# A change to a kernel

A Trainium2 kernel in Tile. Each change is traced through the code before it is run; then its result is given, and at the end why.

## The inputs

From the reference program:

~~~python
D_MODEL = 1024
BATCH = 1
SEQ = 1024
DEPTH = 2
A_HEAD_DIM = 64
A_Q_HEADS = 8
A_KV_HEADS = 2
WINDOW = 128
ROPE_THETA = 10000.0
B_HEADS = 4
B_HEAD_DIM = 128
B_CONV = 4
B_CHUNK = 64
LRU_WIDTH = D_MODEL
LRU_BLOCKS = 4
LRU_CONV = 4
LRU_C = 8.0
D_FF = 4 * D_MODEL
A_Q_W = A_Q_HEADS * A_HEAD_DIM
A_KV_W = A_KV_HEADS * A_HEAD_DIM
B_W = B_HEADS * B_HEAD_DIM
HYB_SPLITS = (A_Q_W, A_KV_W, A_KV_W, 3 * B_W, B_W, B_HEADS, B_HEADS)
HYB_PROJ = A_Q_W + 2 * A_KV_W + 4 * B_W + 2 * B_HEADS
MIX_W = A_Q_W + B_W
N_HYB = (DEPTH + 1) // 2
N_REC = DEPTH // 2
DN_ALPHA = (2 * DEPTH) ** 0.25
DN_BETA = (8 * DEPTH) ** -0.25
LN_EPS = 1e-5
NORM_EPS = 1e-6
kernel_name = 'hybrid_swa_deltanet_rglru_deepnorm_trunk'
~~~

The reference program's inputs, by name, type and shape:

~~~text
x: float32 [1, 1024, 1024]
hyb_w_in: float32 [1, 1024, 2824]
hyb_sinks: float32 [1, 8]
hyb_conv_w: float32 [1, 4, 1536]
hyb_a_log: float32 [1, 4]
hyb_dt_bias: float32 [1, 4]
hyb_norm_w: float32 [1, 128]
hyb_w_out: float32 [1, 1024, 1024]
rec_w_in: float32 [1, 1024, 2048]
rec_conv_w: float32 [1, 4, 1024]
rec_conv_b: float32 [1, 1024]
rec_w_a: float32 [1, 4, 256, 256]
rec_b_a: float32 [1, 1024]
rec_w_x: float32 [1, 4, 256, 256]
rec_b_x: float32 [1, 1024]
rec_lambda: float32 [1, 1024]
rec_w_out: float32 [1, 1024, 1024]
ln1_g: float32 [2, 1024]
ln1_b: float32 [2, 1024]
mlp_w1: float32 [2, 1024, 4096]
mlp_w2: float32 [2, 4096, 1024]
ln2_g: float32 [2, 1024]
ln2_b: float32 [2, 1024]
~~~

## The kernel

This version passes the check below. Parts that the changes do not touch are left out, as marked.

~~~python
from contextlib import ExitStack
import numpy as np
import concourse.bass as bass
from concourse import mybir
from concourse._compat import with_exitstack
F32 = mybir.dt.float32
F32R = mybir.dt.float32r
I32 = mybir.dt.int32
AF = mybir.ActivationFunctionType
ALU = mybir.AluOpType
AX = mybir.AxisListType
PSUM = bass.MemoryType.PSUM
P = 128
D = 1024
T = 1024
CH = 512
# ... lines 17 to 35 stand in the diff
    V, G, S, PE = nc.vector, nc.gpsimd, nc.scalar, nc.tensor
    cpool = ctx.enter_context(tc.tile_pool(name="cpool", bufs=1))
    gpool = ctx.enter_context(tc.tile_pool(name="gpool", bufs=14))
    wpool = ctx.enter_context(tc.tile_pool(name="wpool", bufs=2))
    tpool = ctx.enter_context(tc.tile_pool(name="tpool", bufs=14))
    pmm = ctx.enter_context(tc.tile_pool(name="pmm", bufs=4, space=PSUM))
    pmx = ctx.enter_context(tc.tile_pool(name="pmx", bufs=4, space=PSUM))
    dpool = ctx.enter_context(tc.tile_pool(name="dpool", bufs=1, space=bass.MemoryType.DRAM))
    uid = [0]
    def nm(s):
        uid[0] += 1
        return f"{s}_{uid[0]}"
    def gran(dt=F32):
# ... lines 49 to 54 stand in the diff
        return pmm.tile([P, 512], F32, tag="mm", name=nm("mm"))
    def mx_ps():
        return pmx.tile([P, 512], F32, tag="mx", name=nm("mx"))
    def v4(a):
        return a.rearrange("p (a b) -> p a b", a=4)
    def bc_last(a, n):
# ... lines 61 to 78 stand in the diff
    nsink, nexpa, rcs, rcn, hba, hbx = (kc[:, a:a + n] for a, n in
                                         ((0, 8), (8, 4), (12, 8), (20, 8), (28, 8), (36, 8)))
    V.tensor_scalar(nsink, W["sinks"], -1.0, None, ALU.mult)
    S.activation(nexpa, W["alog"], AF.Exp)
    V.tensor_scalar(nexpa, nexpa, -1.0, None, ALU.mult)
    V.tensor_scalar(hba, W["rba"], 0.5, None, ALU.mult)
    V.tensor_scalar(hbx, W["rbx"], 0.5, None, ALU.mult)
    scp = {}
    def softplus(o, x, n):
        t = cpool.tile([P, 6, 16], F32, name=nm("spt"), tag="spt")[:, :, :n]
        ab, e, d, z, z2, p = (t[:, i, :] for i in range(6))
        V.scalar_tensor_tensor(ab, x, -1.0, x, ALU.mult, ALU.max)
        S.activation(e, ab, AF.Exp, scale=-1.0)
        V.tensor_scalar(d, e, 2.0, None, ALU.add)
# ... lines 93 to 96 left out
        for k in (15, 13, 11, 9, 7, 5, 3):
            V.scalar_tensor_tensor(p, p, 1.0 / k, z2, ALU.add, ALU.mult)
        V.scalar_tensor_tensor(p, p, 1.0, z, ALU.add, ALU.mult)
        V.tensor_scalar(ab, x, 0.0, None, ALU.max)
        V.scalar_tensor_tensor(o, p, 2.0, ab, ALU.mult, ALU.add)
    def rsqrt(w, x, t, scale=1.0):
        V.tensor_scalar(w.bitcast(I32), x.bitcast(I32), -0.5, RSQRT_MAGIC, ALU.mult, ALU.add)
        c = 1.0
        for _ in range(3):
# ... lines 106 to 110 left out
            V.scalar_tensor_tensor(w, t, 3.0 * c * c, w, ALU.subtract, ALU.mult)
            c = -2.0 * c * c * c
        V.tensor_scalar(w, w, scale / c, None, ALU.mult)
    nlam = kc[:, 44:52]
    V.tensor_scalar(nlam, W["lam"], -1.0, None, ALU.mult)
    softplus(rcs, nlam, 8)
    V.tensor_scalar(rcn, rcs, 4.0, None, ALU.mult)
    V.tensor_scalar(rcs, rcs, -4.0, None, ALU.mult)
    wcount = [0]
    def wblock(src, n=1024):
        st = wpool.tile([P, 1024], F32, tag="ws", name=nm("ws"), bufs=3)[:, :n]
        nc.sync.dma_start(st, src)
# ... lines 123 to 128 stand in the diff
            S.copy(h, st)
        if wcount[0] % 4 == 0:
            G.tensor_tensor(l, st, h, ALU.subtract)
# ... lines 132 to 160 stand in the diff
                              I["xT"][:, 2 * k2:2 * k2 + 2, c * CH:(c + 1) * CH])
            for j in range(2):
# ... lines 163 to 178 stand in the diff
                for t in range(NT):
# ... lines 180 to 186 stand in the diff
        nc.scalar.dma_start(t[:, :1024], I["ln"][2 * which:2 * which + 1, :].to_broadcast([P, 1024]))
        nc.scalar.dma_start(t[:, 1024:], I["ln"][2 * which + 1:2 * which + 2, :].to_broadcast([P, 1024]))
        return t
    def layernorm(v, g, yT, n):
        st = cpool.tile([P, 24], F32, tag="lns", name=nm("lns"), bufs=4)
# ... lines 192 to 194 left out
        V.tensor_scalar(st[:, 14:15], st[:, 13:14], LN_EPS, None, ALU.add)
        rsqrt(st[:, 15:16], st[:, 14:15], st[:, 16:17])
        V.scalar_tensor_tensor(v, v, st[:, 12:13], g[:, :1024], ALU.subtract, ALU.mult)
        V.scalar_tensor_tensor(v, v, st[:, 15:16], g[:, 1024:], ALU.mult, ALU.add)
        if yT is not None:
            for q in range(2):
                ps = mx_ps()
                for k in range(4):
                    f = (4 * q + k) * P
                    PE.transpose(ps[:, k * P:(k + 1) * P], v[:, f:f + P], ident)
                h, l = yT.quad(q, n)
                split_ps(h, l, v4(ps))
    def ytile(yg, n):
        return yg[n // 2][:, (n % 2) * 1024:(n % 2 + 1) * 1024]
    def mlp(layer, c, yT, yg):
        w1, w2 = I[f"w1_{layer}"], I[f"w2_{layer}"]
        for e in range(8):
# ... lines 212 to 221 stand in the diff
                sh.append(h)
                sl.append(l)
                yield
            for half in range(2):
                ps = [mm_ps() for _ in range(NT)]
                for p in range(2):
                    wh, wl = wblock(w2[(e * 2 + half) * 2 + p])
                    for j in range(2):
                        f = 2 * p + j
                        for n in range(NT):
                            a, b = n * P, (n + 1) * P
                            mm3(ps[n], sh[f][:, a:b], sl[f][:, a:b], wh[:, j * 512:(j + 1) * 512],
                                wl[:, j * 512:(j + 1) * 512], f == 0, f == 3)
                    if p == 1:
                        for n in range(NT):
                            y = ytile(yg, n)[:, half * 512:(half + 1) * 512]
                            if e == 0:
# ... lines 239 to 276 stand in the diff
        xv = x.rearrange("p (h d) -> p h d", d=32)
        av = a.rearrange("p (h d) -> p h d", d=32)
        bv = b.rearrange("p (h d) -> p h d", d=32)
        G.tensor_tensor(av, xv, cs, ALU.mult)
        V.tensor_tensor(bv, xv, sn, ALU.mult)
# ... lines 282 to 293 stand in the diff
        qT = a
# ... lines 295 to 305 stand in the diff
        mx, nmx, den, es = (sc[:, i * 8:(i + 1) * 8] for i in range(4))
        yield
        pm = []
        for gp in range(2):
            ps = [mx_ps().rearrange("p (g k) -> p g k", g=2) for _ in range(2)]
            for g2 in range(2):
                g = 2 * gp + g2
                for i, (kk, _) in enumerate(keys):
                    for h in range(2):
# ... lines 315 to 321 stand in the diff
                                           ALU.add, ALU.max, mx[:, i:i + 1])
                pm.append(pt)
        V.scalar_tensor_tensor(nmx, mx, -0.125, nsink, ALU.mult, ALU.min)
        V.tensor_tensor(es, W["sinks"], nmx, ALU.add)
        S.activation(es, es, AF.Exp)
        yield
        for m in range(4):
            for g2 in range(2):
                i = 2 * (2 * (m // 2) + g2) + m % 2
                S.activation(pm[m][:, g2, :w], pm[m][:, g2, :w], AF.Exp, bias=nmx[:, i:i + 1], scale=0.125,
                             accum_out=den[:, i:i + 1])
# ... lines 333 to 366 stand in the diff
    def delta_scalars(c, st):
        t = cpool.tile([P, 5, 4, NT], F32, tag="dsc", name=nm("dsc"), bufs=2)
        bl = st["ba"][:, :, 0:4].rearrange("p n h -> p h n")
        al = st["ba"][:, :, 4:8].rearrange("p n h -> p h n")
        beta, g, eG, et, el = (t[:, i] for i in range(5))
        S.activation(beta, bl, AF.Tanh, scale=0.5)
        V.tensor_scalar(beta, beta, 0.5, 0.5, ALU.mult, ALU.add)
        V.tensor_tensor(g, al, bc_last(W["dt"], NT), ALU.add)
        gf = g.rearrange("p h n -> p (h n)")
        softplus(gf, gf, 16)
        V.tensor_tensor(g, g, bc_last(nexpa, NT), ALU.mult)
        ps = mx_ps()
        for i, m in enumerate((U, M1, ones)):
            PE.matmul(ps[:, i * 16:(i + 1) * 16], m, gf, start=True, stop=True)
        S.activation(t[:, 2:5].rearrange("p a h n -> p (a h n)"), ps[:, :48], AF.Exp)
        st["beta"], st["g"], st["eG"], st["et"], st["el"] = beta, g, eG, et, el
# ... lines 383 to 390 stand in the diff
        else:
            G.tensor_scalar(y, raw[:, 0:512], wt(0), bias, ALU.mult, ALU.add)
        G.tensor_tensor(y, y, tmp, ALU.add)
        for j in range(2, 4):
            V.scalar_tensor_tensor(y, raw[:, j:j + 512], wt(j), y, ALU.mult, ALU.add)
    def head_front(c, h, x, d):
        for j, name in enumerate("kqv"):
            ps = proj_fm(I["hin_fm"][h * 4 + j], x)
            i = h * 3 + j
            raw = t2w()
            if c == 0:
                G.memset(raw[:, 0:3], 0.0)
            else:
                G.tensor_copy(raw[:, 0:3], halo[:, i, :])
# ... lines 405 to 413 stand in the diff
            yield
    def head_mid(c, h, st, d, oT, x):
        k, q, vv = d["k"], d["q"], d["v"]
        beta, g, eG, et, el, neG = (st[n][:, h, :] for n in ("beta", "g", "eG", "et", "el", "neG"))
# ... lines 418 to 493 stand in the diff
        for n in range(NT):
            a = slice(n * P, (n + 1) * P)
            pt = mx_ps()
            first = c == 0 and n == 0
            R = sv[:, a]
            if not first:
                PE.matmul(pt[:, 0:P], k[:, a], Sh, start=True, stop=True)
                PE.matmul(pt[:, P:2 * P], q[:, a], Sh, start=True, stop=True)
                V.scalar_tensor_tensor(R, pt[:, 0:P], neG[:, n:n + 1], R, ALU.mult, ALU.add)
                S.activation(O[:, a], pt[:, P:2 * P], AF.Copy, scale=eG[:, n:n + 1])
            PE.matmul(pt[:, 2 * P:3 * P], X[:, a], R, start=True, stop=True)
            S.activation(vt[:, a], pt[:, 2 * P:3 * P], AF.Copy, scale=bb[:, n:n + 1])
            PE.matmul(pt[:, 0:P], kt[:, a], vt[:, a], start=True, stop=True)
            PE.matmul(pt[:, 3 * P:], QK[:, a], vt[:, a], start=True, stop=True)
            if first:
                V.tensor_copy(Sh, pt[:, 0:P])
                V.tensor_copy(O[:, a], pt[:, 3 * P:])
            else:
                V.scalar_tensor_tensor(Sh, Sh, el[:, n:n + 1], pt[:, 0:P], ALU.mult, ALU.add)
# ... lines 513 to 519 stand in the diff
        for n in range(NT):
            a = slice(n * P, (n + 1) * P)
            S.activation(M[:, a], O[:, a], AF.Square, accum_out=sso[:, n:n + 1])
        rq = rho[:, 4:8]
        V.tensor_tensor(v2, sso, rq, ALU.mult)
        V.tensor_tensor(v2, v2, rq, ALU.mult)
        V.tensor_scalar(v2, v2, 1.0 / (128.0 * 128.0), EPS, ALU.mult, ALU.add)
        rsqrt(rs, v2, tmp[:, 0:4], scale=0.5 * 128.0 ** -0.5)
        V.tensor_tensor(rs, rs, rq, ALU.mult)
        G.tensor_tensor(v4(O), v4(O), bc_last(rs, P), ALU.mult)
        ps = mx_ps()
        for n in range(NT):
            a = slice(n * P, (n + 1) * P)
            PE.transpose(ps[:, a], O[:, a], ident)
        V.scalar_tensor_tensor(z, ps, W["nw"], z, ALU.mult, ALU.mult)
        S.copy(oT.h(4 + h), z)
        V.tensor_tensor(oT.l(4 + h), z, oT.h(4 + h), ALU.subtract)
        yield
    rhalo = cpool.tile([P, 8, 3], F32, name="rhalo")
    rlast = cpool.tile([P, 8], F32, name="rlast")
    def rec_block(c, b, x, hT):
        xc, xch, xcl = [], [], []
        for j in range(2):
            i = 2 * b + j
            ps = proj_fm(I["rin"][4 * b + j], x)
            raw = t2w()
            if c == 0:
                G.memset(raw[:, 0:3], 0.0)
            else:
                G.tensor_copy(raw[:, 0:3], rhalo[:, i, :])
            S.copy(raw[:, 3:515], ps)
            if c == 0:
# ... lines 552 to 560 stand in the diff
            xch.append(h)
            xcl.append(l)
            yield
        wh, wl = wblock(I["rg"][b])
        whv = wh.rearrange("p (g k c) -> p g k c", g=2, k=2)
        wlv = wl.rearrange("p (g k c) -> p g k c", g=2, k=2)
        for j in range(2):
            i = 2 * b + j
            gp = []
            for g in range(2):
# ... lines 571 to 574 left out
                gp.append(ps)
            r, a = t2(), t2()
            S.activation(r, gp[0], AF.Tanh, bias=hba[:, i:i + 1], scale=0.5)
            iv = t2()
            S.activation(iv, gp[1], AF.Tanh, bias=hbx[:, i:i + 1], scale=0.5)
            S.activation(a, r, AF.Exp, bias=rcs[:, i:i + 1], scale=rcs[:, i:i + 1])
            S.activation(r, r, AF.Tanh, bias=rcn[:, i:i + 1], scale=rcn[:, i:i + 1])
# ... lines 582 to 592 left out
            yield
            ps = proj_fm(I["rin"][4 * b + 2 + j], x)
            g2 = t2()
            S.activation(g2, ps, AF.Square)
            V.scalar_tensor_tensor(g2, g2, 1.0 / GELU_C, ps, ALU.add, ALU.mult)
            S.activation(g2, g2, AF.Tanh, scale=GELU_C * GELU_S)
            V.scalar_tensor_tensor(g2, g2, 1.0, ps, ALU.add, ALU.mult)
            V.scalar_tensor_tensor(g2, g2, 0.5, hh, ALU.mult, ALU.mult)
            S.copy(hT.h(i), g2)
            V.tensor_tensor(hT.l(i), g2, hT.h(i), ALU.subtract)
            yield
    def run(gen):
        for _ in gen:
            pass
    def weave(main, side, n_main, n_side):
        done = 0
        for i, _ in enumerate(main):
            want = (i + 1) * n_side / n_main
            while side is not None and done < want:
                if next(side, "end") == "end":
                    side = None
# ... lines 614 to 653 stand in the diff
            y = ytile(yg, n)
            layernorm(y, g, yT, n)
# ... lines 656 to 687 stand in the diff
def _tm(w, width):
    k, n = w.shape
    return np.ascontiguousarray(
        w.reshape(k // 256, 2, P, n // width, width).transpose(3, 0, 2, 1, 4).reshape(-1, P, 2 * width))
def _layout(inputs):
    a = {k: np.asarray(v) for k, v in inputs.items()}
    r = {}
    x = a["x"][0]
    r["x"] = np.ascontiguousarray(x)
    r["xT"] = np.ascontiguousarray(x.T.reshape(KT, P, T).transpose(1, 0, 2))
    w = a["hyb_w_in"][0]
    qc = np.array([(kv * 4 + g) * 64 + d for g in range(4) for kv in range(2) for d in range(64)])
    r["hin_q"] = _tm(w[:, qc], 512)
    r["hin_kv"] = _tm(np.concatenate([w[:, 512:768], w[:, 2816:2824]], axis=1), 264)
    qkv = w[:, 768:2304]
    cols, taps = [], []
    for h in range(4):
        for off in (512, 0, 1024):
            cols.append(768 + off + h * P + np.arange(P))
            taps.append(off + h * P + np.arange(P))
        cols.append(2304 + h * P + np.arange(P))
# ... lines 709 to 726 left out
    def put(name, v):
        o, n = SM[name]
        sm[:, o:o + n] = v
# ... lines 730 to 733 left out
    put("hcw", a["hyb_conv_w"][0][:, np.concatenate(taps)].reshape(4, 12, P).transpose(2, 1, 0).reshape(P, 48))
    put("rcw", a["rec_conv_w"][0].reshape(4, 8, P).transpose(2, 1, 0).reshape(P, 32))
    for n, k in (("rcb", "rec_conv_b"), ("rba", "rec_b_a"), ("rbx", "rec_b_x"), ("lam", "rec_lambda")):
        put(n, a[k][0].reshape(8, P).T)
    r["small"] = sm
    r["consts"] = _consts()
    return r
def _consts():
    c = np.zeros((P, CM_W), np.float32)
    i = np.arange(P)
    def put(name, v):
        o, n = CM[name]
        c[:, o:o + n] = v
    put("ident", np.eye(P))
    put("U", i[:, None] <= i[None, :])
    put("M1", i[:, None] > i[None, :])
    q, k = i[:, None], i[None, :]
    put("amask", np.concatenate([np.where(k > q, 0.0, NEG), np.where(k <= q, 0.0, NEG)], axis=1))
    half = 32
    f = np.float32
    inv = f(10000.0) ** (-np.arange(half, dtype=f) / f(half))
# ... lines 755 to 763 stand in the diff
    import concourse.tile as _tile
    from concourse.bass_utils import run_bass_kernel_spmd as _run
    nc = _bacc.Bacc("TRN2", target_bir_lowering=False, num_devices=1)
    arrays = _layout(inputs)
    aps = {k: nc.dram_tensor(k, v.shape, mybir.dt.from_np(v.dtype), kind="ExternalInput").ap()
           for k, v in arrays.items()}
    out = nc.dram_tensor("out", (T, D), F32, kind="ExternalOutput").ap()
# ... lines 771 to 773 left out
    return r.results[0]["out"].reshape(1, T, D)
~~~

## The check

Each version is built for the chip and then run in the instruction-level simulator with its race detector on. The run must end, and the outputs must be finite and agree with the reference within bounds. A version can fail by a data race, a semaphore race, a deadlock, NaN or inf, wrong values, a read of memory that it has not written, or a refusal by the build. The simulator fills memory that was never written with NaN and refuses most reads of bytes that still belong to an earlier tile. Tile gives a tile its slot at its first write; tiles of one tag take their slots in the order in which the code first writes them, while other ready work may be reordered; a deadlock over slots is found when the kernel is built.

## Change 1, to the kernel above

~~~diff
--- before.py
+++ after.py
@@ -17,19 +17,22 @@
 NT = CH // P
 KT = D // P
 ALPHA = 4 ** 0.25
+LEAD = 40
+LAG = 3
 LN_EPS = 1e-5
 EPS = 1e-6
 NEG = -1.0e30
 RSQRT_MAGIC = 1597463007.0
 GELU_C = 0.044715
 GELU_S = 0.7978845608028654
-LEVELS = (1, 2, 4, 8, 16, 32, 64)
+LEVELS = (2, 4, 8, 16)
 SM = dict(sinks=(0, 8), alog=(8, 4), dt=(12, 4), nw=(16, 1), hcw=(17, 48), rcw=(65, 32), rcb=(97, 8),
           rba=(105, 8), rbx=(113, 8), lam=(121, 8))
 SM_W = 129
-CM = dict(ident=(0, 128), U=(128, 128), M1=(256, 128), amask=(384, 256), cos=(640, 256), sin=(896, 256))
-CM_LVL = 1152
-CM_W = CM_LVL + len(LEVELS) * 128
+CM = dict(ident=(0, 128), U=(128, 128), M1=(256, 128), amask=(384, 256), cos=(640, 256), sin=(896, 256),
+          blk=(1152, 128), nm1=(1280, 32), eye=(1312, 32))
+CM_LVL = 1344
+CM_W = CM_LVL + len(LEVELS) * 32
 @with_exitstack
 def trunk(ctx: ExitStack, tc, I, out):
     nc = tc.nc
@@ -49,6 +52,8 @@
         return gpool.tile([P, 2048], dt, tag="g", name=nm("g"))
     def t2(dt=F32):
         return tpool.tile([P, 516], dt, tag="t", name=nm("t"))[:, :512]
+    def s2t(dt=F32):
+        return tpool.tile([P, 516], dt, tag="s", name=nm("s"), bufs=10)[:, :512]
     def t2w():
         return tpool.tile([P, 516], F32, tag="t", name=nm("t"))
     def mm_ps():
@@ -61,18 +66,14 @@
         return a.unsqueeze(2).to_broadcast([P, a.shape[1], n])
     def bc_mid(a, n):
         return a.unsqueeze(1).to_broadcast([P, n, a.shape[1]])
-    csb = cpool.tile([P, CM_LVL], F32, name="csb")
-    nc.scalar.dma_start(csb, I["consts"][:, :CM_LVL])
-    lst = gran()[:, :CM_W - CM_LVL]
-    nc.scalar.dma_start(lst, I["consts"][:, CM_LVL:])
-    lsb = cpool.tile([P, CM_W - CM_LVL], mybir.dt.bfloat16, name="lsb")
-    V.tensor_copy(lsb, lst)
+    csb = cpool.tile([P, CM_W], F32, name="csb")
+    nc.scalar.dma_start(csb, I["consts"])
     sm = cpool.tile([P, SM_W], F32, name="sm")
     nc.scalar.dma_start(sm, I["small"])
     C = {k: csb[:, o:o + n] for k, (o, n) in CM.items()}
     W = {k: sm[:, o:o + n] for k, (o, n) in SM.items()}
     ident, U, M1 = C["ident"], C["U"], C["M1"]
-    lvl = {b: lsb[:, i * 128:(i + 1) * 128] for i, b in enumerate(LEVELS)}
+    lvl = {b: csb[:, CM_LVL + i * 32:CM_LVL + (i + 1) * 32] for i, b in enumerate(LEVELS)}
     ones = cpool.tile([P, P], F32, name="ones")
     G.memset(ones, 1.0)
     kc = cpool.tile([P, 64], F32, name="kc")
@@ -123,6 +124,7 @@
         h = wpool.tile([P, 1024], F32R, tag="wh", name=nm("wh"))[:, :n]
         l = wpool.tile([P, 1024], F32R, tag="wl", name=nm("wl"))[:, :n]
         wcount[0] += 1
+        unit()
         if wcount[0] % 3 == 0:
             V.tensor_copy(h, st)
         else:
@@ -132,29 +134,34 @@
         else:
             V.tensor_tensor(l, st, h, ALU.subtract)
         return h, l
+    NOSYNC = mybir.DependencyInfo(mybir.DependencyClass.NoSync, mybir.DependencyReason.SCHED_ONLY)
+    dense = dict(last=None, prev=None)
+    def unit():
+        dense["prev"] = dense["last"]
     def mm3(ps, lh, ll, rh, rl, start, stop):
-        PE.matmul(ps, lh, rh, start=start, stop=False)
+        first = PE.matmul(ps, lh, rh, start=start, stop=False)
+        if dense["prev"] is not None:
+            tc.add_manual_dep(first.ins, dense["prev"].ins.name, NOSYNC, reason="dense order")
         PE.matmul(ps, lh, rl, start=False, stop=False)
-        PE.matmul(ps, ll, rh, start=False, stop=stop)
+        dense["last"] = PE.matmul(ps, ll, rh, start=False, stop=stop)
     class ActT:
         def __init__(self):
-            self.hg = [gran(F32R) for _ in range(2)]
-            self.lg = [gran(F32R) for _ in range(2)]
-        def _v(self, g, k, a, b):
-            return g[k // 4].rearrange("p (k t) -> p k t", k=4)[:, k % 4, a:b]
+            self.g = {}
+        def _g(self, hl, q):
+            if (hl, q) not in self.g:
+                self.g[hl, q] = gran(F32R)
+            return self.g[hl, q].rearrange("p (k t) -> p k t", k=4)
         def h(self, k, a=0, b=CH):
-            return self._v(self.hg, k, a, b)
+            return self._g("h", k // 4)[:, k % 4, a:b]
         def l(self, k, a=0, b=CH):
-            return self._v(self.lg, k, a, b)
+            return self._g("l", k // 4)[:, k % 4, a:b]
         def quad(self, q, n):
             a, b = n * P, (n + 1) * P
-            return (self.hg[q].rearrange("p (k t) -> p k t", k=4)[:, :, a:b],
-                    self.lg[q].rearrange("p (k t) -> p k t", k=4)[:, :, a:b])
+            return self._g("h", q)[:, :, a:b], self._g("l", q)[:, :, a:b]
     def split_ps(h, l, ps):
         S.copy(h, ps)
         V.tensor_tensor(l, ps, h, ALU.subtract)
-    def load_xT(c):
-        x = ActT()
+    def load_xT(c, x):
         for k2 in range(KT // 2):
             st = wpool.tile([P, 1024], F32, tag="ws", name=nm("ws"), bufs=3)[:, :1024]
             nc.sync.dma_start(st.rearrange("p (k t) -> p k t", k=2),
@@ -163,16 +170,18 @@
                 k = 2 * k2 + j
                 S.copy(x.h(k), st[:, j * 512:(j + 1) * 512])
                 V.tensor_tensor(x.l(k), st[:, j * 512:(j + 1) * 512], x.h(k), ALU.subtract)
-        return x
+            yield
     def proj_fm(src, x):
         wh, wl = wblock(src)
         ps = mm_ps()
         for k in range(KT):
             mm3(ps, wh[:, k * P:(k + 1) * P], wl[:, k * P:(k + 1) * P], x.h(k), x.l(k), k == 0, k == KT - 1)
         return ps
-    def proj_tm(srcs, x, n, nk=KT):
+    def proj_tm(srcs, x, n, nk=KT, pre=None):
         ps = [mm_ps() for _ in range(NT)]
         for k2, src in enumerate(srcs):
+            if pre is not None:
+                next(pre, None)
             wh, wl = wblock(src, 2 * n)
             for j in range(2):
                 k = 2 * k2 + j
@@ -180,7 +189,7 @@
                     a, b = t * P, (t + 1) * P
                     mm3(ps[t][:, :n], x.h(k, a, b), x.l(k, a, b), wh[:, j * n:(j + 1) * n],
                         wl[:, j * n:(j + 1) * n], k == 0, k == nk - 1)
-            yield ps
+        return ps
     gb = {}
     def load_gb(which):
         t = gran()
@@ -212,10 +221,9 @@
             sh, sl = [], []
             for f in range(4):
                 ps = proj_fm(w1[e * 4 + f], yT)
-                r = tpool.tile([P, 512], F32, tag="r", name=nm("r"), bufs=2)
+                r = s2t()
                 S.activation(r, ps, AF.Relu)
-                h = tpool.tile([P, 512], F32R, tag="sh", name=nm("sh"), bufs=4)
-                l = tpool.tile([P, 512], F32R, tag="sl", name=nm("sl"), bufs=4)
+                h, l = s2t(F32R), s2t(F32R)
                 S.activation(h, r, AF.Square)
                 G.tensor_tensor(r, r, r, ALU.mult)
                 V.tensor_tensor(l, r, h, ALU.subtract)
@@ -239,38 +247,41 @@
                                 V.scalar_tensor_tensor(y, y, ALPHA, ps[n], ALU.mult, ALU.add)
                             else:
                                 V.tensor_tensor(y, y, ps[n], ALU.add)
-                    yield
-    def out_proj(w, oT, resid, g, yT):
+                yield
+    def out_proj(w, oT, resid, g, yT, res):
         yg = [gran() for _ in range(2)]
+        res["yg"] = yg
         for n in range(NT):
             nc.scalar.dma_start(ytile(yg, n), resid(n))
         for half in range(2):
-            for ps in proj_tm([w[half * 4 + i] for i in range(4)], oT, 512):
-                yield
+            ps = proj_tm([w[half * 4 + i] for i in range(4)], oT, 512)
             for n in range(NT):
                 y = ytile(yg, n)[:, half * 512:(half + 1) * 512]
                 V.scalar_tensor_tensor(y, y, ALPHA, ps[n], ALU.mult, ALU.add)
+            yield
         for n in range(NT):
             layernorm(ytile(yg, n), g, yT, n)
-        out_proj.yg = yg
+            yield
     att = dict(kT=None, v=None)
-    def attn_proj(c, x, st):
-        for ps in proj_tm([I["hin_q"][i] for i in range(4)], x, 512):
-            yield
-        st["q"] = []
-        for n in range(NT):
-            q = t2()
-            S.copy(q, ps[n])
-            st["q"].append(q)
-        for ps in proj_tm([I["hin_kv"][i] for i in range(4)], x, 264):
-            yield
+    def q_proj(c, x, st):
+        ps = proj_tm([I["hin_q"][i] for i in range(4)], x, 512)
+        qg = gran()
+        st["q"] = [qg[:, n * 512:(n + 1) * 512] for n in range(NT)]
+        for n in range(NT):
+            S.copy(st["q"][n], ps[n])
+        yield
+    def kv_proj(c, x, st, pre):
+        ps = proj_tm([I["hin_kv"][i] for i in range(4)], x, 264, pre=pre)
         st["ba"] = cpool.tile([P, NT, 8], F32, tag="ba", name=nm("ba"), bufs=2)
-        st["kv"] = []
-        for n in range(NT):
-            kv = cpool.tile([P, 256], F32, tag="kv", name=nm("kv"), bufs=5)
-            S.copy(kv, ps[n][:, :256])
+        st["k"] = cpool.tile([P, NT, P], F32, tag="kraw", name=nm("kraw"))
+        st["v"] = []
+        for n in range(NT):
+            v = cpool.tile([P, P], F32, tag="vraw", name=nm("vraw"), bufs=5)
+            S.copy(st["k"][:, n, :], ps[n][:, :128])
+            S.copy(v, ps[n][:, 128:256])
             S.copy(st["ba"][:, n, :], ps[n][:, 256:264])
-            st["kv"].append(kv)
+            st["v"].append(v)
+        yield
     def rope(x, nh, t, a, b):
         cs = C["cos"].rearrange("p (t d) -> p t d", t=8)[:, t, :].unsqueeze(1).to_broadcast([P, 2 * nh, 32])
         sn = C["sin"].rearrange("p (t d) -> p t d", t=8)[:, t, :].unsqueeze(1).to_broadcast([P, 2 * nh, 32])
@@ -282,12 +293,15 @@
         x4, a4, b4 = (z.rearrange("p (h s d) -> p h s d", s=2, d=32) for z in (x, a, b))
         V.tensor_tensor(x4[:, :, 0, :], a4[:, :, 0, :], b4[:, :, 1, :], ALU.subtract)
         V.tensor_tensor(x4[:, :, 1, :], a4[:, :, 1, :], b4[:, :, 0, :], ALU.add)
-    def attn_block(c, n, st, oT):
+    def bass_gh(a, m):
+        v = a.rearrange("p (gp g h) -> p gp g h", gp=2, g=2)
+        return v[:, m // 2, :, m % 2]
+    def attn_block(c, n, st, oT, tl):
         t = c * NT + n
-        q, kv = st["q"][n], st["kv"][n]
-        a, b = t2(), t2()
+        q, kr, vr = st["q"][n], st["k"][:, n, :], st["v"][n]
+        a, b = tl(), tl()
         rope(q, 8, t, a, b)
-        rope(kv[:, :128], 2, t, a[:, :128], b[:, :128])
+        rope(kr, 2, t, a[:, :128], b[:, :128])
         ps = mx_ps()
         for g in range(4):
             PE.transpose(ps[:, g * P:(g + 1) * P], q[:, g * P:(g + 1) * P], ident)
@@ -295,11 +309,11 @@
         S.copy(qT, ps)
         kT = cpool.tile([P, P], F32, tag="kT", name=nm("kT"), bufs=3)
         ps = mx_ps()
-        PE.transpose(ps[:, :P], kv[:, :128], ident)
+        PE.transpose(ps[:, :P], kr, ident)
         V.tensor_copy(kT, ps[:, :P])
         pk, pv = att["kT"], att["v"]
-        keys = ([(pk, pv)] if pk is not None else []) + [(kT, kv)]
-        att["kT"], att["v"] = kT, kv
+        keys = ([(pk, pv)] if pk is not None else []) + [(kT, vr)]
+        att["kT"], att["v"] = kT, vr
         k0 = 2 - len(keys)
         w = len(keys) * P
         sc = cpool.tile([P, 40], F32, tag="asc", name=nm("asc"), bufs=2)
@@ -315,7 +329,7 @@
                         PE.matmul(ps[h][:, g2, i * P:(i + 1) * P], qT[h * 64:(h + 1) * 64, g * P:(g + 1) * P],
                                   kk[h * 64:(h + 1) * 64, :], start=True, stop=True)
             for h in range(2):
-                pt = t2().rearrange("p (g k) -> p g k", g=2)
+                pt = tl().rearrange("p (g k) -> p g k", g=2)
                 for g2 in range(2):
                     i = 2 * (2 * gp + g2) + h
                     V.tensor_tensor_reduce(pt[:, g2, :w], ps[h][:, g2, :w], C["amask"][:, k0 * P:], 1.0, NEG,
@@ -333,34 +347,21 @@
         V.tensor_tensor(den, den, es, ALU.add)
         V.reciprocal(den, den)
         yield
+        for m in range(4):
+            r = bass_gh(den, m).unsqueeze(2).to_broadcast([P, 2, w])
+            G.tensor_tensor(pm[m][:, :, :w], pm[m][:, :, :w], r, ALU.mult)
         po = mx_ps()
-        for m in range(4):
-            ps = mx_ps()
-            for g2 in range(2):
-                for i in range(len(keys)):
-                    j = 2 * g2 + i
-                    PE.transpose(ps[:, j * P:(j + 1) * P], pm[m][:, g2, i * P:(i + 1) * P], ident)
-            pT = pm[m].rearrange("p h k -> p (h k)")
-            cp = S.copy if m % 2 else V.tensor_copy
-            if len(keys) == 2:
-                cp(pT, ps)
-            else:
-                cp(pT[:, 0:P], ps[:, 0:P])
-                cp(pT[:, 2 * P:3 * P], ps[:, 2 * P:3 * P])
-            for g2 in range(2):
-                hd = 2 * (2 * (m // 2) + g2) + m % 2
-                for i, (_, vv) in enumerate(keys):
-                    j = 2 * g2 + i
-                    PE.matmul(po[:, hd * 64:(hd + 1) * 64], pT[:, j * P:(j + 1) * P],
-                              vv[:, P + (m % 2) * 64:P + (m % 2 + 1) * 64], start=(i == 0), stop=(i == len(keys) - 1))
-        o = q
-        V.tensor_tensor(o.rearrange("p (h d) -> p h d", d=64), po.rearrange("p (h d) -> p h d", d=64),
-                        bc_last(den, 64), ALU.mult)
-        ps = mx_ps()
-        for g in range(4):
-            PE.transpose(ps[:, g * P:(g + 1) * P], o[:, g * P:(g + 1) * P], ident)
+        for i, (_, vv) in enumerate(keys):
+            for h in range(2):
+                ps = mx_ps()
+                for g in range(4):
+                    PE.transpose(ps[:, g * P:(g + 1) * P], pm[2 * (g // 2) + h][:, g % 2, i * P:(i + 1) * P], ident)
+                pT = tl()
+                (S.copy if h else V.tensor_copy)(pT, ps)
+                PE.matmul(po[h * 64:(h + 1) * 64, :], vv[:, h * 64:(h + 1) * 64], pT, start=(i == 0),
+                          stop=(i == len(keys) - 1))
         h, l = oT.quad(0, n)
-        split_ps(h, l, v4(ps))
+        split_ps(h, l, v4(po))
         yield
     halo = cpool.tile([P, 12, 3], F32, name="halo")
     Sst = [cpool.tile([P, P], F32, name=f"S{h}") for h in range(4)]
@@ -383,8 +384,7 @@
         neG = cpool.tile([P, 4, NT], F32, tag="neG", name=nm("neG"), bufs=2)
         V.tensor_scalar(neG, eG, -1.0, None, ALU.mult)
         st["neG"] = neG
-    def conv4(raw, y, wt, bias=None):
-        tmp = t2()
+    def conv4(raw, y, tmp, wt, bias=None):
         G.tensor_scalar(tmp, raw[:, 1:513], wt(1), None, ALU.mult)
         if bias is None:
             G.tensor_scalar(y, raw[:, 0:512], wt(0), None, ALU.mult)
@@ -405,9 +405,8 @@
             S.copy(raw[:, 3:515], ps)
             if c == 0:
                 G.tensor_copy(halo[:, i, :], raw[:, 512:515])
-            y = t2()
-            conv4(raw, y, lambda k: W["hcw"][:, i * 4 + k:i * 4 + k + 1])
-            u = t2()
+            y, u = t2(), t2()
+            conv4(raw, y, u, lambda k: W["hcw"][:, i * 4 + k:i * 4 + k + 1])
             S.activation(u, y, AF.Tanh, scale=0.5)
             V.scalar_tensor_tensor(u, u, 1.0, y, ALU.add, ALU.mult)
             d[name] = u
@@ -418,76 +417,106 @@
         sc = cpool.tile([P, 64], F32, tag="hsc", name=nm("hsc"), bufs=2)
         s2, rho, tmp = sc[:, 0:8], sc[:, 8:16], sc[:, 16:24]
         sh, bb, sso, v2, rs = (sc[:, 24 + 4 * i:28 + 4 * i] for i in range(5))
-        ps = mx_ps()
+        XC = t2()
+        Bc, Xc, Tc, Mc = (XC[:, i * P:(i + 1) * P] for i in range(4))
+        kt = t2()
         for i, u in enumerate((k, q)):
-            sq = t2()
-            S.activation(sq, u, AF.Square)
+            ps = mx_ps()
             for n in range(NT):
-                PE.matmul(ps[:, 4 * i + n:4 * i + n + 1], sq[:, n * P:(n + 1) * P], ones[:, 0:1], start=True, stop=True)
-        V.tensor_scalar(s2, ps[:, :8], 4.0 * EPS, None, ALU.add)
+                PE.transpose(ps[:, n * P:(n + 1) * P], u[:, n * P:(n + 1) * P], ident)
+            if i == 0:
+                V.tensor_tensor(v4(kt), v4(ps), bc_last(et, P), ALU.mult)
+            for n in range(NT):
+                S.activation(XC[:, n * P:(n + 1) * P], ps[:, n * P:(n + 1) * P], AF.Square,
+                             accum_out=s2[:, 4 * i + n:4 * i + n + 1])
+        V.tensor_scalar(s2, s2, 4.0 * EPS, None, ALU.add)
         rsqrt(rho, s2, tmp)
         V.scalar_tensor_tensor(sh, s2[:, 0:4], 0.5, rho[:, 0:4], ALU.mult, ALU.mult)
         V.tensor_tensor(bb, rho[:, 0:4], rho[:, 0:4], ALU.mult)
         V.tensor_tensor(bb, bb, beta, ALU.mult)
         yield
-        ps = mx_ps()
-        for n in range(NT):
-            PE.transpose(ps[:, n * P:(n + 1) * P], k[:, n * P:(n + 1) * P], ident)
-        kt = t2()
-        V.tensor_tensor(v4(kt), v4(ps), bc_last(et, P), ALU.mult)
+        E = t2()
+        G.tensor_tensor(v4(E), bc_mid(U, 4), bc_last(g, P), ALU.mult)
+        ps = mx_ps()
+        PE.matmul(ps, M1, E, start=True, stop=True)
+        S.activation(E, ps, AF.Exp)
+        pk = mx_ps()
+        for n in range(NT):
+            PE.matmul(pk[:, n * P:(n + 1) * P], k[:, n * P:(n + 1) * P], k[:, n * P:(n + 1) * P], start=True, stop=True)
+        pq = mx_ps()
+        for n in range(NT):
+            PE.matmul(pq[:, n * P:(n + 1) * P], k[:, n * P:(n + 1) * P], q[:, n * P:(n + 1) * P], start=True, stop=True)
+        yield
+        QK = t2()
+        V.tensor_tensor(QK, pq, E, ALU.mult)
+        G.tensor_tensor(v4(QK), v4(QK), bc_mid(U, 4), ALU.mult)
+        B = E
+        for n in range(NT):
+            a = slice(n * P, (n + 1) * P)
+            V.scalar_tensor_tensor(B[:, a], pk[:, a], bb[:, n:n + 1], E[:, a], ALU.mult, ALU.mult)
         ps = mx_ps()
         for n in range(NT):
             PE.transpose(ps[:, n * P:(n + 1) * P], vv[:, n * P:(n + 1) * P], ident)
         sv = vv
         V.tensor_tensor(v4(sv), v4(ps), bc_last(sh, P), ALU.mult)
-        E = t2()
-        G.tensor_tensor(v4(E), bc_mid(U, 4), bc_last(g, P), ALU.mult)
-        ps = mx_ps()
-        PE.matmul(ps, M1, E, start=True, stop=True)
-        S.activation(E, ps, AF.Exp)
-        G.tensor_tensor(v4(E), v4(E), bc_mid(U, 4), ALU.mult)
-        yield
-        pq = mx_ps()
-        for n in range(NT):
-            PE.matmul(pq[:, n * P:(n + 1) * P], k[:, n * P:(n + 1) * P], q[:, n * P:(n + 1) * P], start=True, stop=True)
-        QK = t2()
-        V.tensor_tensor(QK, pq, E, ALU.mult)
-        pk = mx_ps()
-        for n in range(NT):
-            PE.matmul(pk[:, n * P:(n + 1) * P], k[:, n * P:(n + 1) * P], k[:, n * P:(n + 1) * P], start=True, stop=True)
-        G.tensor_tensor(v4(E), v4(E), bc_last(bb, P), ALU.mult)
-        B = E
-        V.tensor_tensor(B, pk, E, ALU.mult)
-        yield
-        ps = mx_ps()
-        for n in range(NT):
-            PE.transpose(ps[:, n * P:(n + 1) * P], B[:, n * P:(n + 1) * P], ident)
-        M, X, Tm = t2(), t2(), t2()
-        V.tensor_tensor(v4(M), v4(ps), bc_mid(lvl[1], 4), ALU.mult)
-        G.tensor_tensor(v4(Tm), bc_mid(ident, 4), v4(M), ALU.subtract)
-        ps = mx_ps()
-        for n in range(NT):
-            PE.transpose(ps[:, n * P:(n + 1) * P], Tm[:, n * P:(n + 1) * P], ident)
-        V.tensor_copy(X, ps)
-        yield
-        for b in LEVELS[1:]:
+        yield
+        Bcv, Xcv, Tcv, Mcv = (z.rearrange("p (n c) -> p n c", n=4) for z in (Bc, Xc, Tc, Mc))
+        Bv = v4(B)
+        grp = [slice(32 * i, 32 * i + 32) for i in range(4)]
+        for i in range(4):
+            (S.copy if i % 2 else G.tensor_copy)(Bcv[grp[i]], Bv[grp[i], :, grp[i]])
+        V.tensor_tensor(Xcv, Bcv, bc_mid(C["nm1"], 4), ALU.mult)
+        V.tensor_tensor(Xcv, Xcv, bc_mid(C["eye"], 4), ALU.add)
+        V.transpose(Tc, Xc)
+        for b in LEVELS:
             ps = mx_ps()
             for n in range(NT):
-                a = slice(n * P, (n + 1) * P)
-                PE.matmul(ps[:, a], B[:, a], Tm[:, a], start=True, stop=True)
-            V.tensor_tensor(v4(M), v4(ps), bc_mid(lvl[b], 4), ALU.mult)
-            p3 = mx_ps()
+                for i in range(4):
+                    PE.matmul(ps[grp[i], n * 32:n * 32 + 32], Bcv[grp[i], n, :], Tcv[grp[i], n, :], start=True, stop=True)
+            V.tensor_tensor(Mcv, ps[:, :P].rearrange("p (n c) -> p n c", n=4), bc_mid(lvl[b], 4), ALU.mult)
             for n in range(NT):
-                a = slice(n * P, (n + 1) * P)
-                PE.matmul(p3[:, a], M[:, a], X[:, a], start=True, stop=True)
-            if b != LEVELS[-1]:
-                p2 = mx_ps()
-                for n in range(NT):
-                    a = slice(n * P, (n + 1) * P)
-                    PE.matmul(p2[:, a], X[:, a], M[:, a], start=True, stop=True)
-                V.tensor_tensor(Tm, Tm, p2, ALU.subtract)
-            V.tensor_tensor(X, X, p3, ALU.subtract)
-            yield
+                for i in range(4):
+                    PE.matmul(ps[grp[i], P + n * 32:P + n * 32 + 32], Mcv[grp[i], n, :], Xcv[grp[i], n, :], start=True,
+                              stop=True)
+            V.tensor_tensor(Xc, Xc, ps[:, P:2 * P], ALU.subtract)
+            V.transpose(Tc, Xc)
+            yield
+        X = t2()
+        Xv = v4(X)
+        V.tensor_tensor(X.rearrange("p (n b c) -> p n b c", n=4, b=4), Xcv.unsqueeze(2).to_broadcast([P, 4, 4, 32]),
+                        C["blk"].rearrange("p (b c) -> p b c", b=4).unsqueeze(1).to_broadcast([P, 4, 4, 32]), ALU.mult)
+        ps = mx_ps()
+        psv = ps[:, :P].rearrange("p (n c) -> p n c", n=4)
+        for e in (0, 2):
+            for n in range(NT):
+                PE.matmul(psv[grp[e + 1], n, :], Bv[grp[e], n, grp[e + 1]], Tcv[grp[e], n, :], start=True, stop=True)
+        V.tensor_copy(Mcv[grp[1]], psv[grp[1]])
+        S.copy(Mcv[grp[3]], psv[grp[3]])
+        for e in (0, 2):
+            for n in range(NT):
+                PE.matmul(ps[grp[e], P + n * 32:P + n * 32 + 32], Mcv[grp[e + 1], n, :], Xcv[grp[e + 1], n, :], start=True,
+                          stop=True)
+        ps2v = ps[:, P:2 * P].rearrange("p (n c) -> p n c", n=4)
+        V.tensor_scalar(Xv[grp[0], :, grp[1]], ps2v[grp[0]], -1.0, None, ALU.mult)
+        S.activation(Xv[grp[2], :, grp[3]], ps2v[grp[2]], AF.Copy, scale=-1.0)
+        yield
+        TT = t2()
+        Tq = TT[0:64, 0:256].rearrange("p (n c) -> p n c", n=4)
+        Mq = TT[64:128, 0:256].rearrange("p (n c) -> p n c", n=4)
+        ps = mx_ps()
+        for n in range(NT):
+            PE.transpose(ps[0:64, n * 64:n * 64 + 64], Xv[0:64, n, 0:64], ident[0:64, 0:64])
+        V.tensor_copy(TT[0:64, 0:256], ps[0:64, 0:256])
+        ps = mx_ps()
+        for n in range(NT):
+            PE.matmul(ps[64:128, n * 64:n * 64 + 64], Bv[0:64, n, 64:128], Tq[:, n, :], start=True, stop=True)
+        V.tensor_copy(TT[64:128, 0:256], ps[64:128, 0:256])
+        ps = mx_ps()
+        for n in range(NT):
+            PE.matmul(ps[0:64, n * 64:n * 64 + 64], Mq[:, n, :], Xv[64:128, n, 64:128], start=True, stop=True)
+        V.tensor_scalar(Xv[0:64, :, 64:128], ps[0:64, 0:256].rearrange("p (n c) -> p n c", n=4), -1.0, None, ALU.mult)
+        yield
+        M, Tm = XC, E
         vt = M
         O = Tm
         Sh = Sst[h]
@@ -513,7 +542,7 @@
                 V.tensor_tensor(O[:, a], O[:, a], pt[:, 3 * P:], ALU.add)
             yield
         ps = proj_fm(I["hin_fm"][h * 4 + 3], x)
-        z = t2()
+        z = TT
         S.activation(z, ps, AF.Tanh, scale=0.5)
         V.scalar_tensor_tensor(z, z, 1.0, ps, ALU.add, ALU.mult)
         yield
@@ -552,9 +581,10 @@
                 G.tensor_copy(rhalo[:, i, :], raw[:, 512:515])
             y = t2()
             wt = lambda k: W["rcw"][:, i * 4 + k:i * 4 + k + 1]
-            conv4(raw, y, wt, W["rcb"][:, i:i + 1])
             h = t2(F32R)
             l = t2(F32R)
+            tmp = t2()
+            conv4(raw, y, tmp, wt, W["rcb"][:, i:i + 1])
             S.copy(h, y)
             V.tensor_tensor(l, y, h, ALU.subtract)
             xc.append(y)
@@ -614,40 +644,36 @@
                 done += 1
         if side is not None:
             run(side)
-    def hybrid(c, x, oT, st):
-        yield from attn_proj(c, x, st)
-        delta_scalars(c, st)
+    def heads(c, st, x, oT, fill):
         d = [dict() for _ in range(4)]
-        f = head_front(c, 0, x, d[0])
-        for n in range(NT):
-            for _ in attn_block(c, n, st, oT):
-                yield
-            if n > 0 and next(f, "end") != "end":
-                yield
-        yield from f
+        yield from head_front(c, 0, x, d[0])
         for h in range(4):
             f = head_front(c, h + 1, x, d[h + 1]) if h < 3 else iter(())
             for i, _ in enumerate(head_mid(c, h, st, d[h], oT, x)):
                 yield
                 if i >= 2 and i % 3 == 0 and next(f, "end") != "end":
                     yield
+                if next(fill, "end") != "end":
+                    yield
             yield from f
-    N_HYB = 8 + 4 + 16 + 16 + 4 * 17
-    N_MLP = 64
-    N_REC = 4 * 6
-    y2 = [dpool.tile([CH, D], F32, name=f"y2_{c}", tag=f"y2_{c}") for c in range(2)]
-    xT = [load_xT(0), None]
-    st = [dict(), dict()]
-    oT = [ActT(), None]
-    hyA = hybrid(0, xT[0], oT[0], st[0])
-    run(hyA)
-    xT[1] = load_xT(1)
-    g = load_gb(0)
-    yT = ActT()
-    run(out_proj(I["hout"], oT[0], lambda n: I["x"][n * P:(n + 1) * P, :], g, yT))
-    ygA, yTA = out_proj.yg, yT
-    oT[1] = ActT()
-    weave(mlp(0, 0, yTA, ygA), hybrid(1, xT[1], oT[1], st[1]), N_MLP - 4, N_HYB)
+    def attention(c, x, st, oT, tl):
+        yield from q_proj(c, x, st)
+        for n in range(NT):
+            yield from attn_block(c, n, st, oT, tl)
+    def hybrid(c, x, oT, st, overlap):
+        yield from kv_proj(c, x, st, load_xT(c, x))
+        delta_scalars(c, st)
+        a = attention(c, x, st, oT, s2t if overlap else t2)
+        if overlap:
+            yield from heads(c, st, x, oT, a)
+            yield from a
+        else:
+            yield from heads(c, st, x, oT, iter(()))
+            yield from a
+    def mixed_in(w, oT, resid, which, res):
+        g = load_gb(which)
+        res["yT"] = ActT()
+        yield from out_proj(w, oT, resid, g, res["yT"], res)
     def ln2(layer, yg, c, yT, spill):
         g = load_gb(2 * layer + 1)
         for n in range(NT):
@@ -656,32 +682,46 @@
             dst = y2[c] if spill else out
             r0 = n * P if spill else c * CH + n * P
             nc.scalar.dma_start(dst[r0:r0 + P, :], y)
-    g = load_gb(0)
-    yT = ActT()
-    run(out_proj(I["hout"], oT[1], lambda n: I["x"][CH + n * P:CH + (n + 1) * P, :], g, yT))
-    ygB, yTB = out_proj.yg, yT
-    y2TA = ActT()
-    ln2(0, ygA, 0, y2TA, True)
+            yield
+    def seq(*gs):
+        for g in gs:
+            yield from g
     def rec(c, x, hT):
         for b in range(4):
             yield from rec_block(c, b, x, hT)
-    hT = ActT()
-    weave(mlp(0, 1, yTB, ygB), rec(0, y2TA, hT), N_MLP - 8, N_REC)
-    g = load_gb(2)
-    yT = ActT()
-    run(out_proj(I["rout"], hT, lambda n: y2[0][n * P:(n + 1) * P, :], g, yT))
-    ygA, yTA = out_proj.yg, yT
-    y2TB = ActT()
-    ln2(0, ygB, 1, y2TB, True)
-    hT = ActT()
-    weave(mlp(1, 0, yTA, ygA), rec(1, y2TB, hT), N_MLP - 8, N_REC)
-    g = load_gb(2)
-    yT = ActT()
-    run(out_proj(I["rout"], hT, lambda n: y2[1][n * P:(n + 1) * P, :], g, yT))
-    ygB, yTB = out_proj.yg, yT
-    ln2(1, ygA, 0, None, False)
-    run(mlp(1, 1, yTB, ygB))
-    ln2(1, ygB, 1, None, False)
+    y2 = [dpool.tile([CH, D], F32, name=f"y2_{c}", tag=f"y2_{c}") for c in range(2)]
+    xT = [ActT(), ActT()]
+    oT = [ActT(), ActT()]
+    st = [dict(), dict()]
+    r = [[dict(), dict()], [dict(), dict()]]
+    def xres(c):
+        return lambda n: I["x"][c * CH + n * P:c * CH + (n + 1) * P, :]
+    def y2res(c):
+        return lambda n: y2[c][n * P:(n + 1) * P, :]
+    N_HYB = 1 + 1 + 16 + 12 + 4 * 17
+    hyA = hybrid(0, xT[0], oT[0], st[0], True)
+    hyB = seq(hybrid(1, xT[1], oT[1], st[1], False), mixed_in(I["hout"], oT[1], xres(1), 0, r[0][1]))
+    for _ in range(LEAD):
+        next(hyA)
+    na = nb = 0
+    done = False
+    for _ in hyA:
+        na += 1
+        while nb * LAG < na:
+            next(hyB)
+            nb += 1
+    run(mixed_in(I["hout"], oT[0], xres(0), 0, r[0][0]))
+    weave(mlp(0, 0, r[0][0]["yT"], r[0][0]["yg"]), hyB, 48, N_HYB + 6 - nb)
+    def rec_side(c):
+        hT, yT = ActT(), ActT()
+        yield from ln2(0, r[0][c]["yg"], c, yT, True)
+        yield from rec(c, yT, hT)
+        yield from mixed_in(I["rout"], hT, y2res(c), 2, r[1][c])
+    N_REC = 4 + 4 * 6 + 6
+    weave(mlp(0, 1, r[0][1]["yT"], r[0][1]["yg"]), rec_side(0), 48 - 8, N_REC)
+    weave(mlp(1, 0, r[1][0]["yT"], r[1][0]["yg"]), rec_side(1), 48 - 8, N_REC)
+    weave(mlp(1, 1, r[1][1]["yT"], r[1][1]["yg"]), ln2(1, r[1][0]["yg"], 0, None, False), 48, 48)
+    run(ln2(1, r[1][1]["yg"], 1, None, False))
 def _fm(w):
     k, n = w.shape
     return np.ascontiguousarray(w.reshape(k // P, P, n // P, P).transpose(2, 1, 0, 3).reshape(n // P, P, k))
@@ -755,9 +795,13 @@
     ang = np.arange(T, dtype=f)[:, None] * inv[None, :].astype(f)
     put("cos", np.cos(ang).astype(f).reshape(8, P, 32).transpose(1, 0, 2).reshape(P, 256))
     put("sin", np.sin(ang).astype(f).reshape(8, P, 32).transpose(1, 0, 2).reshape(P, 256))
+    put("blk", q // 32 == k // 32)
+    r, c32 = (i % 32)[:, None], np.arange(32)[None, :]
+    put("eye", r == c32)
+    put("nm1", np.where((r % 2 == 0) & (c32 == r + 1), -1.0, 0.0))
     for j, b in enumerate(LEVELS):
-        m = (q // (2 * b) == k // (2 * b)) & (q % (2 * b) >= b) & (k % (2 * b) < b)
-        c[:, CM_LVL + j * 128:CM_LVL + (j + 1) * 128] = m
+        m = (r // (2 * b) == c32 // (2 * b)) & (r % (2 * b) >= b) & (c32 % (2 * b) < b)
+        c[:, CM_LVL + j * 32:CM_LVL + (j + 1) * 32] = m
     return c
 def kernel(**inputs):
     import concourse.bacc as _bacc
~~~

### Trace

1. Hunks, in order.
- Constants: LEAD=40 and LAG=3 are new, LEVELS has 4 entries, CM gains blk/nm1/eye, and CM_W = 1344 + 128 = 1472.
- `s2t`: tag "s", 10 slots, in tpool. Tag "t" keeps the pool's 14.
- csb is 1472 columns; lsb and lst are gone.
- `wblock` calls `unit()`; `mm3` adds a NoSync dependency between dense units.
- `ActT` takes its grans at first use; `load_xT` becomes a generator; `proj_tm` has no yields inside.
- MLP temporaries move to tag "s"; it yields once per half.
- `out_proj`, `q_proj`, `kv_proj`: queries in one gran, new tags kraw and vraw.
- `attn_block`: takes `tl`, normalises before the transposes, and accumulates into `po` by 64-partition halves.
- `conv4` gets tmp from its caller.
- `head_mid`: compact 32x32 inverse, then 64, then 128; new tiles XC and TT.
- Driver: hyA and hyB interleave, then weaves with mixed_in, rec_side and ln2.
- `_consts`: puts for blk, eye, nm1 and the 32-wide levels.

2. Space. Old "r", "sh", "sl" were 10 x 2048 B; "s" is 10 x 2064 B plus padding. Constants go from 4608 + 1792 = 6400 B to 5888 B. kv was 5 x 1024 = 5120 B; kraw plus vraw are 2048 + 2560 = 4608 B. The total falls, so nothing new overflows.

3. Constants. csb is loaded whole before `lvl`, `C["nm1"]`, `C["eye"]` and `C["blk"]` are read, and each column range is filled by a put or by the level loop. Every name has a writer.

4. Operands of the small matmuls. `Bcv[grp[i], n, :]` and `Tcv[grp[i], n, :]` both start at partition 32i, and the output starts at 32i, so the tile is (32i, 32i). Do different row tiles meet in one bank? They do share the bank, but each writes another quadrant. The Trainium skill's PSUM page measures the two-row-tile collision within one bank x quadrant; its quoted AWS text is stricter, so some risk stays. The bridge matmuls write quadrant e+1 from rows e, and then quadrant e from rows e+1, again distinct quadrants for e = 0 and 2.

5. gpool, 14 slots. During hyA: xT0 4, qg 1, oT0 4, xT1 4 = 13. During mlp(0,0) with hyB: yT 4, yg 2, xT1 4, two quads of oT1, qg = 13; after `q_proj`, xT1 releases 4 before `quad(0, n)` takes 2. rec_side: yT 4, yg 2, y2T 4, hT 4 = 14, the old yg and g being finished. Does mixed_in then exceed it? y2T is gone by then, and its yT is first written after the projection has consumed hT. It fits.

6. Yields of `head_mid`: i=0 (scalars), 1 (pk, pq), 2 (QK, sv), 3 to 6 (four levels), 7 (block X, bridge), 8 (TT), 9 to 12 (chunks), 13 (z), 14 (end): 15. Attention yields 1 + 16 = 17. N_HYB assumes 17 per head, but it only paces the weave, whose tail runs the rest.

7. Order of hyA. y1 kv; y2 to y4 front 0. Head 0 with fills is y5 to y37. Head 1: i0 y38, fill y39, i1 y40, fill y41 (the last), i2 y42, i3 y43, front y44, y45, y46, i6 y47, front y48, i7 y49, i8 y50, i9 y51, front y52, then y53 to y57. Head 2: i0 y58, i1 y59, i2 y60, i3 y61, front y62. LEAD consumes y1 to y40, so na = y - 40. hyB steps at na = 1, 4, 7, 10, 13, 16, 19, 22: y41, 44, 47, 50, 53, 56, 59, 62, each step after that yield. Its steps are kv, three fronts, i0, i1, i2, i3.

8. mx, 4 slots. hyB holds pk and pq from y56 until after y59; hyA takes its own at y59. That makes 4. The next piece is hyB's i2, which consumes its pq and pk before `ps = mx_ps()` is first written. It fits in code order, with no margin.

9. Tag "t", 14 slots, one head alone. Live until the chunks: k, q, vv (sv is vv), kt, XC, E (also B), QK = 7 after i2; X makes 8 at i7, TT 9 at i8. A front adds raw, y, u. At i9: 9 + 2 finished u + 3 = 14. One chain alone just fits.

10. Tag "t" with both chains, first squeeze. After y50 hyA has 9 plus two u tiles = 11, and hyB has 2 plus a front's 3: 16. Is that fatal? hyA's head 1 already owns X and TT, so chunks i9 to i12 need no new "t" tile. They need `pt` from mx, of which hyB's blocked i0 holds at most two. That ready work may run ahead, and it frees k, q, vv, kt, XC, QK and X. This squeeze resolves.

11. Second squeeze, at y62. hyA's head 2 has passed i2 and i3: k, q, vv, kt, XC, E, QK = 7. hyB's head 0 passed i2 after y59: another 7. All 14 slots are taken. At y62 `head_front(c, 3, ...)` needs `raw = t2w()`, a fifteenth tile.

12. Can one of the 14 be released first? k and q are read by `PE.matmul(pt[:, 0:P], k[:, a], Sh, ...)` and its q twin. kt, QK, sv and `vt = M` (in XC) are read in the chunk loop, and E becomes `O = Tm`. The chunk loop multiplies by `X[:, a]`, and `X = t2()` is first written in the i7 piece. For hyA that is after y62; for hyB it is later still. Tiles of one tag take slots in code order, so both X tiles queue behind this `raw`. Levels i3 to i6 may run ahead but free nothing. raw waits for chunks, chunks wait for X, X waits for raw: a cycle.

13. Does this hang on an exact yield count? No. With hyB past i2 holding 7, hyA's X alone would be the eighth of its own and the fifteenth in all, before TT or any front. Tag "s" holds only attention and MLP temporaries, so it relieves nothing, and no printed line raises tpool's `bufs=14`.

14. Tag "s": attention lives at 4 pm and a pT = 5; MLP at f=3 has 6 + r, h, l = 9 of 10. `unit()` links follow code order, so they add no backward edge. mm tiles are consumed before each yield.

15. Weighing. The diagonal tiles in one bank are a possible hazard, but only at run time. The slot cycle on "t" comes first, on every schedule that keeps first-write order, and would be met while building. The forecast is a deadlock.

Verdict before the run: it deadlocks (chance of passing: 6 in 100).

### Result

The version deadlocked.

~~~text
DeadlockException: Deadlock detected!
Tile g_449_3541 (needed by I-3544, InstDMACopy from kernel.py::255) is waiting for a slot of tag 'g' of pool 'gpool' (bufs=14); all of that tag's slots are held by g_113_845, g_114_846, g_17_197, g_18_199, g_198_1381, g_199_1383, g_231_1527, g_232_1529, g_241_1601, g_242_1603, g_447_3537, g_448_3540, g_7_123, g_8_125.
Tile t_350_2493 (needed by I-2494, InstMemset from kernel.py::402) is waiting for a slot of tag 't' of pool 'tpool' (bufs=14); all of that tag's slots are held by t_265_1783, t_276_1856, t_286_2007, t_293_2051, t_306_2136, t_314_2187, t_317_2207, t_318_2208, t_327_2298, t_333_2342, t_334_2343, t_337_2378, t_341_2393, t_343_2406.
Tile wh_436_3435 (needed by I-3437, InstTensorCopy from kernel.py::129) is waiting for a slot of tag 'wh' of pool 'wpool' (bufs=2); all of that tag's slots are held by wh_391_2944, wh_406_3093.
Tile mm_393_2948 (needed by I-2949, InstMatmult from kernel.py::142) is waiting for a slot of tag 'mm' of pool 'pmm' (bufs=4); all of that tag's slots are held by mm_349_2468, mm_360_2663, mm_367_2706, mm_382_2835.
Tile ws_457_3580 (needed by I-3581, InstDMACopy from kernel.py::123) is waiting for a slot of tag 'ws' of pool 'wpool' (bufs=3); all of that tag's slots are held by ws_435_3433, ws_439_3466, ws_454_3550.
If the tiles on a line above must be live at the same time, raise bufs= for their tag or give some of them another tag.
  line 815, in kernel: with _tile.TileContext(nc) as tc:
~~~

## Trying a fix

Steps 11 and 12 found this fault: t_350_2493, needed by the InstMemset of `raw`, is step 11's fifteenth tile, against tag 't' with bufs=14. The g, wh, mm and ws lines follow from it. `LEAD = 40` starts the second chain too early; a later start needs no space.

~~~diff
--- before.py
+++ after.py
@@ -18,5 +18,5 @@
 KT = D // P
 ALPHA = 4 ** 0.25
-LEAD = 40
+LEAD = 72
 LAG = 3
 LN_EPS = 1e-5
~~~

hyB's steps now follow y73, y76, y79, y82, y85 and y88. Its first "t" tile comes after head 2's front peak of 14. At y85 hyA holds 9 and hyB 5, exactly 14; at y88 they hold 3 and 6. Tag "g" peaks at 12 before xT0 is released and at 14 in rec_side; "mx" stays within 4. The margins are zero, and the untested compact inverse could still give wrong values. Chance of passing: 77 in 100.

The patched version passed the check.

The run confirms that the later start removes the slot cycle, and no second fault showed; the patched version was not run on a chip. The patch cures the fault for the check. It gives up overlap: beside hyA, hyB now makes six steps instead of seventeen. `LEAD = 72` is a bare yield count with no slot to spare at y85. The driver loop could instead be gated on hyA's head.

## Why change 1 failed

The stated Tile rule decides the case: tiles of one tag are first written in code order, so the chunks that would free slots cannot run before their `X`, which stands behind the refused `raw`. That the fourteen ids are the two sevens is likely, since the message names no roles. Before the change `run(hyA)` ended before the second chain began, so one chain alone held tag "t".

On a chip. The build stops while the instructions are being ordered, so no program exists and nothing reaches a chip.

The trace in hindsight. The forecast of a deadlock was right, by the true cause. Steps 7, 11 and 12 decided it, and their yield order and tile counts hold on a recount. Step 10 is false where the chunks are said to free "k, q, vv, kt, XC, QK and X": XC is `M`, written again by the later `AF.Square` activation, so the chunks free six. Step 10's conclusion stands, as the tile refused is the later one. The diagonal-tile doubt of step 4 is in the patched version as well; its simulator pass does not settle the chip.

To carry over. When generator chains that share one pool tag are interleaved, add up all the chains' live tiles at each step. Where the sum would pass the tag's slots, check whether the next first write precedes, in code order, the tile whose consumers would free a slot.
